# A change to a kernel

A Trainium2 kernel in raw Bass. Each change is traced through the code before it is run; then its result is given, and at the end why.

## The inputs

From the reference program:

~~~python
D_MODEL = 1024
BATCH = 1
SEQ = 256
DEPTH = 2
HEAD_DIM = 64
ROT_DIM = HEAD_DIM // 4
ROPE_THETA = 500000.0
A_HEADS = D_MODEL // HEAD_DIM
A_KV_HEADS = 4
A_GROUP = A_HEADS // A_KV_HEADS
CMP_BLOCK = 32
CMP_STRIDE = 16
CMP_HID = 256
SLC_BLOCK = 64
N_SEL = 16
NSA_WIN = 512
Q_BLOCK = 128
A_Q = A_HEADS * HEAD_DIM
A_KV = A_KV_HEADS * HEAD_DIM
A_SPLITS = tuple(A_Q + i * A_KV for i in range(7))
A_IN = A_Q + 6 * A_KV + 3 * A_HEADS
B_HEADS = D_MODEL // HEAD_DIM
B_KV_HEADS = 2
B_GROUP = B_HEADS // B_KV_HEADS
SWA_WIN = 128
SWA_BLOCK = 128
B_Q = B_HEADS * HEAD_DIM
B_KV = B_KV_HEADS * HEAD_DIM
D_FF = 2816
N_EXPERTS = 8
TOP_K = 2
D_FF_EXPERT = 3584
MOE_BLOCK = 128
N_A_LAYERS = DEPTH // 2
N_B_LAYERS = DEPTH - N_A_LAYERS
N_DENSE = (DEPTH + 1) // 2
N_MOE = DEPTH // 2
ALPHA = (2 * DEPTH) ** 0.25
BETA = (8 * DEPTH) ** -0.25
LN_EPS = 1e-5
NEG = -1e30
FORCE = 1e9
kernel_name = "yoco_nsa_swa_sink_moe_deepnorm"
_drawn_inputs = setup_inputs
def setup_inputs(seed: int = 0) -> dict:
    key = jax.random.key(seed)
    ks = jax.random.split(key, 20)
    f32 = jnp.float32
    nrm = lambda k, shape, s: jax.random.normal(k, shape, f32) * s
    return {
        "x": nrm(ks[0], (BATCH, SEQ, D_MODEL), 1.0),
        "positions": jnp.arange(SEQ, dtype=jnp.int32)[None, :] + jax.random.randint(ks[1], (BATCH, 1), 0, 4096, dtype=jnp.int32),
        "w_in_a": nrm(ks[2], (N_A_LAYERS, D_MODEL, A_IN), D_MODEL ** -0.5),
        "w_out_a": nrm(ks[3], (N_A_LAYERS, A_Q, D_MODEL), BETA * A_Q ** -0.5),
        "cmp_pos": nrm(ks[4], (N_A_LAYERS, 2, CMP_BLOCK, HEAD_DIM), 0.1),
        "cmp_w1": nrm(ks[5], (N_A_LAYERS, 2, CMP_BLOCK * HEAD_DIM, CMP_HID), (CMP_BLOCK * HEAD_DIM) ** -0.5),
        "cmp_w2": nrm(ks[6], (N_A_LAYERS, 2, CMP_HID, HEAD_DIM), CMP_HID ** -0.5),
        "w_kv_shared": nrm(ks[7], (D_MODEL, 2 * B_KV), D_MODEL ** -0.5),
        "w_q_b": nrm(ks[8], (N_B_LAYERS, D_MODEL, B_Q), D_MODEL ** -0.5),
        "w_out_b": nrm(ks[9], (N_B_LAYERS, B_Q, D_MODEL), BETA * B_Q ** -0.5),
        "sinks_b": nrm(ks[10], (N_B_LAYERS, B_HEADS), 0.5),
        "ln_g": 1.0 + nrm(ks[11], (DEPTH, 2, D_MODEL), 0.02),
        "ln_b": nrm(ks[12], (DEPTH, 2, D_MODEL), 0.02),
        "dense_w_in": nrm(ks[13], (N_DENSE, D_MODEL, 2 * D_FF), D_MODEL ** -0.5),
        "dense_w_out": nrm(ks[14], (N_DENSE, D_FF, D_MODEL), BETA * D_FF ** -0.5),
        "moe_router": nrm(ks[15], (N_MOE, D_MODEL, N_EXPERTS), D_MODEL ** -0.5),
        "moe_w_in": nrm(ks[16], (N_MOE, N_EXPERTS, D_MODEL, 2 * D_FF_EXPERT), D_MODEL ** -0.5),
        "moe_w_out": nrm(ks[17], (N_MOE, N_EXPERTS, D_FF_EXPERT, D_MODEL), BETA * D_FF_EXPERT ** -0.5),
    }
def setup_inputs(seed=0):
    import zlib
    import numpy as np
    out = dict(_drawn_inputs(seed))
    spreads = {}
    factors = {'cmp_pos': 3.519, 'sinks_b': 8.0}
    for name, (base, spread) in spreads.items():
        noise = np.random.default_rng([zlib.crc32(name.encode()), seed]).standard_normal(out[name].shape)
        drawn = base * np.exp(spread * noise) if base else spread * noise
        out[name] = __import__('jax').numpy.asarray(drawn.astype(out[name].dtype))
    for name, factor in factors.items():
        out[name] = (out[name] * factor).astype(out[name].dtype)
    return out
~~~

## The kernel

This version passes the check below. Parts that the changes do not touch are left out, as marked.

~~~python
from contextlib import ExitStack
import concourse.bass as bass
from concourse import mybir
from concourse.bass import ds
F32 = mybir.dt.float32
F32R = mybir.dt.float32r
BF16 = mybir.dt.bfloat16
I32 = mybir.dt.int32
ALU = mybir.AluOpType
ACT = mybir.ActivationFunctionType
X = mybir.AxisListType.X
P = 128
SEQ, D, HD = 256, 1024, 64
NT = SEQ // P
DC = D // P
# ... lines 16 to 21 left out
FF, FFE, NE = 2816, 3584, 8
# ... lines 23 to 27 left out
UNIT = 2048
RING = 7
SPLITS = 3
# ... lines 31 to 33 left out
def weight_items():
    items = [("in_a", c, k) for c in (2, 3, 4) for k in range(2)] + [("in_a", 5, 0)]
    items += [("in_a", 0, k) for k in range(2)]
    items += [("cmp", c, k) for k in range(2) for c in range(2)]
    items += [("in_a", 1, k) for k in range(2)]
    items += [("out_a", c, k) for k in range(2) for c in range(2)]
    items += [("dense_in", c, part) for c in range(FF // 256) for part in range(2)]
    items += [("dense_out", 0, k) for k in range(FF // 256)]
    items += [("q_b", 0, k) for k in range(2)] + [("kv", 0, 0)] + [("q_b", 1, k) for k in range(2)]
    items += [("out_b", c, k) for k in range(2) for c in range(2)]
    return items
ITEMS = weight_items()
N_FIRST = len(ITEMS)
AT = {}
# ... lines 48 to 54 stand in the diff
    return max((m for m in range(n) if m % SPLITS == n % SPLITS and not whole(m)), default=-1)
CAP = 96
GROUPS = CAP // 32
HALF = FFE // 2
BLOCK = HALF // 4
CHUNKS = HALF // P
EXPERT = [(kind, half, c) for half in range(2) for kind in "gu" for c in range(DC)]
# ... lines 62 to 64 left out
_ORDER = [(N_FIRST + n) % RING for n in range(RING)] + [7, 8, 10, 11, 12, 13, 14, 15, 9]
# ... lines 66 to 71 left out
LAST_G = [EXPERT.index(("g", half, DC - 1)) for half in range(2)]
# ... lines 73 to 89 left out
JOBS_A = attention_jobs(("11001111x00y11", "001100111111"), 2)
# ... lines 91 to 102 left out
STAGED_A, LATE_A = (4, 6), (6, 8)
# ... lines 104 to 112 left out
N_DENSE = FF // 256
TURNS = {"cmpkv": 2, "slckv": 1, "winkv": 1, "gate": 1, "q0": 2, "q1": 2, "kv": 1, "qb0": 1, "qb1": 1}
def decoder_kernel(nc, x, positions, w_in_a, w_out_a, cmp_pos, cmp_w1, cmp_w2, w_kv_shared, w_q_b, w_out_b,
                   sinks_b, ln_g, ln_b, dense_w_in, dense_w_out, moe_router, moe_w_in, moe_w_out, out):
    ctx = ExitStack()
    with ctx:
        def sb(name, shape, dt=F32):
            return ctx.enter_context(nc.sbuf_tensor(name, shape, dt))
        def sem(name):
            return ctx.enter_context(nc.semaphore(name))
# ... lines 123 to 193 left out
        pre = place(("pre", [P, NT, D], F32))
        lnp, cmp_x = place(("lnp", [P, 2, D], F32), ("cmp_x", [P, 2, CMP_PAIRS, 64], F32))
        hT, slot9 = place(("hT", [P, DC, 2, SEQ], F32R), ("slot9", [P, UNIT], F32))
        hTh, hTl = hT[:, :, 0, :], hT[:, :, 1, :]
        hTf = slot9[:, :].rearrange("p (c n) -> p c n", c=DC)
        arena, arena_r = place(("arena", [P, 12800], F32), ("arena_r", [P, 12800], F32R))
        def room(at, *shape, of=None):
            n = 1
            for x_ in shape:
                n *= x_
            v = (arena if of is None else of)[:, at:at + n]
            names = "abcd"[:len(shape)]
            if len(shape) > 1:
                v = v.rearrange(f"p ({' '.join(names)}) -> p {' '.join(names)}", **dict(zip(names[1:], shape[1:])))
            return v
        qT = room(0, 8, SEQ)
        qrT = room(2048, 8, SEQ)
        kT = room(4096, 2, 2, SEQ)
        vz = room(5120, NT, 2, 2, P)
        stage = room(6656, 2, 1024)
        kcvT = room(8704, 2, 4, SEQ)
        cmp_in = room(10752, 2, CMP_PAIRS, 64)
        hid = room(10752, CMP_HID)
        hidK = room(11264, 2, 4, 32)
        hidV = room(11520, 2, 2, 2, 64)
        vblk = room(12032, 2, 2, P)
        kcbd = room(12544, 2, 2, 32)
        cmp_room = room(11264, 1408)
        pcT = [room(10752, 4, P), room(11264, 4, P)]
# ... lines 223 to 230 stand in the diff
        act = room(1536, GROUPS, BLOCK)
        actT = room(2880, 2, GROUPS, CHUNKS, 32)
        ysb = room(5568, GROUPS, 256)
        pick = room(6336, NT, CAP)
        put = room(6528, NT, GROUPS, P)
        putT = room(7296, GROUPS, NT, P)
        hp = room(2880, NT, DC, P)
        parts = room(4928, NT, P)
        zeros = room(12288, 512)
        slot_at = [ring[:, s, :] for s in range(RING)] + [room(8192, UNIT), room(10240, UNIT), slot9[:, :]]
        slot_at += [t[:, n, :] for t in (whs, wls) for n in range(SPLITS)]
        psum = ctx.enter_context(nc.psum_tensor("bank", [P, 8, 512], F32))
        bank = [psum[:, i, :] for i in range(8)]
# ... lines 244 to 250 left out
        used = sem("used")
# ... lines 252 to 254 left out
        ln_landed = sem("ln_landed")
# ... lines 256 to 262 left out
        turned = sem("turned")
        moved_a = sem("moved_a")
        moved_v = sem("moved_v")
        high = sem("high")
        lowered = sem("lowered")
# ... lines 268 to 286 left out
        summed = sem("summed")
        heads_high = sem("heads_high")
        heads_out = sem("heads_out")
        nident_ready = sem("nident_ready")
        preloaded = sem("preloaded")
        mixed = sem("mixed")
# ... lines 293 to 306 stand in the diff
        tile_routed = sem("tile_routed")
        parts_a = sem("parts_a")
        parts_v = sem("parts_v")
        routed = sem("routed")
        gap_ready = sem("gap_ready")
        gap_exp = sem("gap_exp")
# ... lines 313 to 340 left out
        zeros_ready = sem("zeros_ready")
        zero_filled = sem("zero_filled")
# ... lines 343 to 345 left out
        xb = nc.dram_tensor("xb", [GROUPS * NE * CAP, D], F32)
# ... lines 347 to 350 left out
        q_b = w_q_b[0].rearrange("(c p) (b a n) -> p c b a n", p=P, b=2, a=2)
# ... lines 352 to 356 left out
        def start_item(sp, n):
# ... lines 358 to 368 left out
            elif kind in ("out_a", "out_b"):
                for b in range(2):
                    dst = slot[b * HD:(b + 1) * HD, :].rearrange("p (r n) -> p r n", r=4)
                    cols = slice(512 * c, 512 * c + 512)
                    src = out_a[b, :, k, :, cols] if kind == "out_a" else out_b[b, :, 4 * k:4 * k + 4, cols]
                    sp.dma_start(dst, src).then_inc(sig, 16)
            elif kind == "dense_in":
                at = k * FF + 256 * c
                sp.dma_start(slot.rearrange("p (c n) -> p c n", c=DC), d_in[:, :, at:at + 256]).then_inc(sig, 32)
            elif kind == "dense_out":
                sp.dma_start(slot.rearrange("p (c n) -> p c n", c=2), d_out[:, 2 * k:2 * k + 2, :]).then_inc(sig, 32)
            elif kind == "kv":
                sp.dma_start(slot.rearrange("p (c n) -> p c n", c=DC), kv_w).then_inc(sig, 32)
            else:
                for b in range(2):
                    sp.dma_start(slot.rearrange("p (c b n) -> p c b n", c=4, b=2)[:, :, b, :],
                                 q_b[:, 4 * k:4 * k + 4, b, c, :]).then_inc(sig, 16)
# ... lines 386 to 396 left out
        def slot_of(n):
            return slot_at[n % RING]
# ... lines 399 to 402 left out
        def expert_used(eng, i, k):
            eng.wait_ge(used, N_FIRST + k + 1 + PER_EXPERT * i)
        def moved(eng, n):
            if n >= 0:
                mine = [m for m in range(n + 1) if MOVER[m] == MOVER[n]]
                eng.wait_ge(moved_v if MOVER[n] == "v" else moved_a, len(mine))
        T_X = 0
        T_A = T_X + 4
        first_a = [T_A + sum(TURNS[p[0]] for p in PROJ_A[:j]) for j in range(len(PROJ_A) - NT)]
        T_HID = first_a[-1] + TURNS["q0"]
        T_JA = T_HID + 1
# ... lines 414 to 427 left out
        job_a, late_a, T_H1 = number_turns(T_JA, JOBS_A, LATE_A, TURNS["q1"])
        first_a += late_a
        T_H2 = T_H1 + 4
        T_B = T_H2 + 4
# ... lines 432 to 435 left out
        T_END = T_H3 + 4
# ... lines 437 to 439 left out
        TBANK = [4 + n % 4 if n < first_a[8] else 4 + n % 2 for n in range(T_END)]
        TBANK[first_a[8]:T_HID] = (4, 5, 6, 7)
        MOVER[first_a[6]:first_a[8]] = "vv"
        MOVER[T_HID] = "v"
        for of_jobs, jobs in ((job_a, JOBS_A), (job_b, JOBS_B)):
            for i, job in enumerate(jobs):
                MOVER[of_jobs[i]] = "a" if job[0] == "main" and job[3] and i % 4 in ((0, 2) if jobs is JOBS_A else (0, 1, 2)) else "v"
# ... lines 447 to 453 stand in the diff
        block = ctx.enter_context(nc.Block())
        @block.sync
        def _(sp):
            for tt in range(NT):
                sp.dma_start(h[:, tt, :], x[0, tt * P:tt * P + P, :]).then_inc(x_landed[tt], 16)
# ... lines 459 to 473 left out
            sp.dma_start(sink[:, :], sinks_b[0:1, :].to_broadcast([P, 16])).then_inc(small_landed, 16)
            for n in range(3, N_FIRST):
                if n >= RING and whole(n - RING):
                    sp.wait_ge(used, n - RING + 1)
# ... lines 478 to 480 left out
            def expert_item(i, k, expert, first=False):
# ... lines 482 to 484 left out
                if not first or before >= 0:
                    sp.wait_ge(used, N_FIRST + before + 1 + PER_EXPERT * i)
                elif s < RING:
                    sp.wait_ge(split, halved(max(n for n in range(N_FIRST) if n % RING == s)))
# ... lines 489 to 492 left out
                else:
                    sp.wait_ge(used, N_FIRST)
                if kind == "o":
                    src = e_out[ds(expert, 1), :, half, 2 * c:2 * c + 2, :]
                    dst = slot_at[s].rearrange("p (m n) -> p m n", m=2)
                    sp.dma_start(dst, src.rearrange("e p m n -> (e p) m n")).then_inc(landed[s], 16)
# ... lines 499 to 529 left out
            for n in range(4):
                if n < 2:
                    sp.wait_ge(first_scaled, n + 1)
                else:
                    sp.wait_ge(h_ready, 12 + n - 1)
# ... lines 535 to 538 left out
        def _(pool):
# ... lines 540 to 605 left out
            pool.wait_ge(h_ready, 4)
            pool.memset(zeros, 0.0).then_inc(zeros_ready, 1)
            normalize(JOBS_B, pooled(JOBS_A, len(JOBS_A)))
            pool.wait_ge(h_ready, 12)
            pool.tensor_scalar(pre[:, :, :], h[:, :, :], ALPHA, None, ALU.mult).then_inc(e_added, 1)
            pool.wait_ge(zero_filled, 16 * 2)
# ... lines 612 to 628 left out
            for q in range(2):
                cols = slice(512 * q, 512 * q + 512)
                pool.wait_ge(pre_scaled, q + 1)
                pool.tensor_tensor(h[:, 0, cols], pre[:, 0, cols], lnp[:, 1, cols], ALU.add).then_inc(first_scaled, 1)
        @block.scalar
        def _(act_e):
            def load_norm(k):
                for part, src in enumerate((ln_g, ln_b)):
                    act_e.dma_start(lnp[:, part, :], src[k // 2, k % 2:k % 2 + 1, :].to_broadcast([P, D]))\
                         .then_inc(ln_landed, 16)
            n_round = [0]
            def split_weights(upto):
                upto = min(upto, N_FIRST)
                for n in range(n_round[0], upto):
                    if whole(n):
                        continue
                    act_e.wait_ge(landed[n % RING], 32 * (n // RING + 1))
                    if n >= SPLITS:
                        act_e.wait_ge(used, halves_last(n) + 1)
                    size = size_of(n)
                    act_e.activation(wh[:, n % SPLITS, 0:size], slot_of(n)[:, 0:size], ACT.Copy).then_inc(rounded, 1)
                n_round[0] = max(n_round[0], upto)
            def turn_h(first, tt):
                for q in range(2):
                    n = 2 * tt + q
                    act_e.wait_ge(turned, first + n + 1)
# ... lines 655 to 660 stand in the diff
            turn_h(T_X, 1)
            act_e.wait_ge(landed[0], 32)
            act_e.activation(wh[:, 0, 1024:UNIT], ring[:, 0, 1024:UNIT], ACT.Copy).then_inc(rounded, 1)
            n_round[0] = 1
            split_weights(SPLITS + 1)
            act_e.wait_ge(trig_in, 1)
# ... lines 667 to 670 left out
            act_e.activation(router32[:, :, 0:NE], router[:, :, :], ACT.Copy).then_inc(router_wide, 1)
            act_e.wait_ge(ident_ready, 1)
            act_e.activation(nident[:, :], ident[:, :], ACT.Copy, scale=-1.0).then_inc(nident_ready, 1)
            def stage_part(j, proj, base, nturn, last):
                kind, _, tt, w = proj[j]
                if j == len(proj) - NT:
                    act_e.wait_ge(late_done, 1 if proj is PROJ_A else 2)
                else:
                    act_e.wait_ge(used, last[j // NT] + 1)
                src = bank[out_bank(proj, j)]
                s = stage[:, j % 2, :]
                if j >= 2:
                    act_e.wait_ge(turned, nturn[j - 2] + TURNS[proj[j - 2][0]])
                if kind == "cmpkv":
                    act_e.activation(s.rearrange("p (g a d) -> p g a d", g=8, a=2)[:, :, 0, :],
                                     src[:, :].rearrange("p (g d) -> p g d", g=8), ACT.Copy).then_inc(staged_a, 1)
# ... lines 687 to 707 left out
            def copy_projection(eng, n, p, t):
                kind, _, tt, _ = p
                eng.wait_ge(turned, n + 1)
                src = bank[TBANK[n]]
                cols = slice(tt * P, tt * P + P)
                if kind == "cmpkv":
                    act_e.activation(kcvT[0:64, t, :, cols], src[0:64, :].rearrange("p (g n) -> p g n", g=4), ACT.Copy)
                    lo = 1 if tt == 0 else 0
                    act_e.activation(kcvT[64:128, t, :, tt * P + lo - 1:tt * P + P - 1],
                                     src[64:128, :].rearrange("p (g n) -> p g n", g=4)[:, :, lo:], ACT.Copy)\
                         .then_inc(moved_a, 1)
                elif kind in ("slckv", "winkv"):
                    act_e.activation(kT[:, :, int(kind == "winkv"), cols],
                                     src[:, 0:256].rearrange("p (g n) -> p g n", g=2), ACT.Copy).then_inc(moved_a, 1)
                elif kind in ("q0", "q1"):
                    pb = int(kind[-1])
                    act_e.activation((qrT if t else qT)[:, 4 * pb:4 * pb + 4, cols],
                                     src[:, :].rearrange("p (g n) -> p g n", g=4), ACT.Copy, scale=SCALE)\
                         .then_inc(moved_a, 1)
                elif kind == "kv":
                    act_e.activation(kT[:, 0, 0, cols], src[:, 0:P], ACT.Copy).then_inc(moved_a, 1)
                else:
                    pb = int(kind[-1])
                    act_e.activation(qrT[:, 4 * pb:4 * pb + 4, cols],
                                     src[:, :].rearrange("p (g n) -> p g n", g=4), ACT.Copy, scale=SCALE)\
                         .then_inc(moved_a, 1)
            def projections(proj, base, first, last, upto):
                for m in range(upto):
# ... lines 736 to 741 left out
                    if m == 1 and proj is PROJ_A:
                        act_e.wait_ge(cmp_sum, 1)
                        act_e.activation(cmp_x[:, :, :, :], cmp_in, ACT.Copy).then_inc(cmp_high, 1)
# ... lines 745 to 750 left out
            act_e.wait_ge(used, n_cmp + 1)
# ... lines 752 to 774 left out
            def attention(jobs, base, mbase, of_jobs, n_out, acc_base, swa, along):
                accs = acc_base
                at = ROUND_B if swa else ROUND_A
                def move_turned(i):
                    if LAG <= i < len(jobs) + LAG and MOVER[of_jobs[i - LAG]] == "a":
                        n = of_jobs[i - LAG]
                        m = mains(jobs, i - LAG)
                        act_e.wait_ge(turned, n + 1)
                        if m >= TURNED:
                            act_e.wait_ge(summed, mbase + m - TURNED + 1)
                        act_e.activation(pT[:, m % TURNED, :], bank[TBANK[n]][:, :], ACT.Copy).then_inc(moved_a, 1)
                for i in range(len(jobs) + LAG_V + 1):
# ... lines 787 to 795 left out
                    if i < len(jobs):
# ... lines 797 to 801 left out
                        else:
                            if i > LAG:
                                act_e.wait_ge(turned, of_jobs[i - LAG - 1] + 1)
# ... lines 805 to 814 left out
                    if i - len(jobs) in (1, 2):
                        preload(i - len(jobs) + 1, i - len(jobs) - 1, 1)
                    if i > LAG_V:
                        _, pb, _, tt, _, _, _, _, closes = jobs[i - LAG_V - 1]
                        if closes:
                            act_e.wait_ge(summed, mbase + mains(jobs, i - LAG_V))
                            act_e.activation(hTh[:, 4 * pb:4 * pb + 4, tt * P:tt * P + P],
                                             bank[6 + tt][:, :].rearrange("p (r n) -> p r n", r=4),
                                             ACT.Copy).then_inc(heads_high, 1)
                            accs += 1
# ... lines 825 to 833 stand in the diff
            def permute(tt):
                act_e.wait_ge(h_ready, 8 + 2 * tt + 2)
                act_e.activation(hp[:, tt, :, :], h[:, tt, :].rearrange("p (q c) -> p c q", c=DC), ACT.Copy).then_inc(permuted, 1)
            def turn_part(q, tt):
                act_e.wait_ge(turned, T_H3 + 2 * tt + q + 1)
                act_e.activation(hTf[:, 4 * q:4 * q + 4, tt * P:tt * P + P],
                                 bank[TBANK[T_H3 + 2 * tt + q]][:, :].rearrange("p (c n) -> p c n", c=4), ACT.Copy)\
                     .then_inc(h_turned_a, 1)
            def norm_part(k, first):
                def root(tt):
                    act_e.wait_ge(var_ready, NT * k + tt + 1)
                    act_e.activation(std[:, tt, 0:1], std[:, tt, 1:2], ACT.Sqrt).then_inc(std_ready, 1)
                root(0)
                if k == 3:
                    act_e.wait_ge(root_inverted, 1)
# ... lines 849 to 855 stand in the diff
                        turn_part(q, 0)
                root(1)
                if k == 2:
                    act_e.wait_ge(tile_routed, 1)
                    act_e.activation(parts[:, 0, :], bank[0][:, 0:P], ACT.Copy).then_inc(parts_a, 1)
                    permute(0)
# ... lines 862 to 908 stand in the diff
            for tt in range(NT):
                take_turned(len(PROJ_B) - 2 * NT + tt, PROJ_B, first_b)
            attention(JOBS_B, len(JOBS_A), mains(JOBS_A, len(JOBS_A)), job_b, AT["out_b"], 4, True, along_b)
            split_weights(N_FIRST)
            norm_part(2, T_H3)
# ... lines 914 to 916 left out
            act_e.activation(xgT[:, 0:4, :], bank[2][:, 0:4 * CAP].rearrange("p (c n) -> p c n", c=4), ACT.Copy)\
# ... lines 918 to 921 left out
            def gate_half(i, half):
# ... lines 923 to 927 left out
                for s in range(GROUPS):
                    act_e.activation(act[:, s, :], bank[s][:, 0:BLOCK], ACT.Silu).then_inc(e_silu, 1)
            def base(tt, j):
                act_e.activation(bank[4 * tt + j][:, 0:256], pre[:, tt, 256 * j:256 * j + 256], ACT.Copy).then_inc(preloaded, 1)
            def expert_step(i, last=False):
# ... lines 933 to 953 left out
                else:
                    act_e.activation(ysb[:, 0:2, :], bank[6][:, :].rearrange("p (s n) -> p s n", s=2), ACT.Copy)
                    act_e.activation(ysb[:, 2, :], bank[7][:, 0:256], ACT.Copy).then_inc(e_y, 1)
# ... lines 957 to 961 left out
        def _(pe):
# ... lines 963 to 969 left out
            def product(out_, lhs, rhs, start, stop):
                (lh, ll), (rh, rl) = lhs, rhs
                pe.matmul(out_, lh, rh, start=start, stop=False, skip_group_check=True)
                pe.matmul(out_, ll, rh, start=False, stop=False, skip_group_check=True)
                return pe.matmul(out_, lh, rl, start=False, stop=stop, skip_group_check=True)
            def both(n, depth, size=UNIT):
                return [part(n, tile, size).rearrange("p (c n) -> p c n", c=depth) for tile in (wh, wl)]
            def turn(n, sources):
# ... lines 978 to 986 left out
                ins.then_inc(turned, 1)
# ... lines 988 to 992 left out
            def keep_warm(b, n, square=identb):
                for _ in range(n):
                    pe.matmul(bank[b][:, :].rearrange("p (k n) -> p k n", n=P), square[:, :],
                              square[:, :].rearrange("p (k n) -> p k n", k=1).to_broadcast([P, 4, P]), start=True, stop=True)
# ... lines 997 to 1001 left out
            def project_part(m, proj, n, first_item, tt):
# ... lines 1003 to 1005 left out
                wts = both(n, depth, DC * w if w < 256 else UNIT)
# ... lines 1007 to 1011 left out
                if tt == NT - 1:
                    ins.then_inc(used, 1)
# ... lines 1014 to 1020 left out
            def project_first():
                for tt in range(NT):
                    pe.wait_ge(high, 2 * tt + 1)
# ... lines 1024 to 1046 left out
                ins.then_inc(used, 1)
# ... lines 1048 to 1059 left out
            def project_gates(n):
                ready(n)
                wts = both(n, DC, DC * 48)
# ... lines 1063 to 1138 left out
            def along_a(i):
# ... lines 1140 to 1145 left out
                if i == 2:
                    there = bank[TBANK[T_HID]]
# ... lines 1148 to 1166 left out
            def attention(jobs, base, mbase, of_jobs, acc_base, n_out, along, late, late_at, mix_at, first):
                for i in range(len(jobs) + LAG_V):
# ... lines 1169 to 1220 left out
                    if LAG <= i < len(jobs) + LAG:
                        j = i - LAG
                        if by_pool(jobs[j]):
                            pe.wait_ge(normed, (0 if jobs is JOBS_A else pooled(JOBS_A, len(JOBS_A))) + pooled(jobs, j + 1))
                        else:
                            pe.wait_ge(normed_v, base - (0 if jobs is JOBS_A else pooled(JOBS_A, len(JOBS_A)))
# ... lines 1227 to 1264 left out
            def mix_part(n0, k, half, tt):
                n = n0 + 2 * k + half
                if half and k == 0:
                    pe.wait_ge(preloaded, (0 if n0 == AT["out_a"] else 6) + tt + 1)
                if tt == 0:
                    ready(n)
                wts = both(n, 4)
# ... lines 1272 to 1275 left out
                if tt == NT - 1:
                    ins.then_inc(used, 1)
# ... lines 1278 to 1284 left out
            def next_h(k, first, tt):
                for n in range(2 * tt, 2 * tt + 2):
                    pe.wait_ge(h_ready, 4 * k + n + 1)
                    q = n % 2
                    before = [m for m in range(first + n) if TBANK[m] == TBANK[first + n]]
                    if before:
                        moved(pe, before[-1])
                    for c in range(4):
                        ins = pe.matmul(bank[TBANK[first + n]][:, c * P:c * P + P],
# ... lines 1294 to 1303 stand in the diff
            def route(tt):
                pe.wait_ge(router_wide, 1)
                for c in range(DC):
                    if c == 0:
                        pe.wait_ge(h_turned_a, 2 * tt + 1)
                    elif c == 4 and tt:
# ... lines 1310 to 1313 left out
                    ins = pe.matmul(bank[0][32 * j:32 * j + 32, tt * P:tt * P + P], router32[:, c, :],
                                    hTf[:, c, tt * P:tt * P + P], start=(tt == 0 and c < 4), stop=(c >= 4),
                                    skip_group_check=True)
                ins.then_inc(tile_routed, 1)
            def add_parts():
                for tt in range(NT):
                    pe.wait_ge((parts_a, parts_v)[tt], 1)
                    ins = pe.matmul(bank[4][:, tt * NE:tt * NE + NE], parts[:, tt, :], quads[:, :], start=True, stop=True,
                                    skip_group_check=True)
                ins.then_inc(routed, 1)
            moved(pe, T_HID - 1)
            moved(pe, T_HID - 2)
# ... lines 1326 to 1365 stand in the diff
                    [(c, tt) for tt in range(NT) for c in range(N_DENSE - 2, N_DENSE)]:
# ... lines 1367 to 1387 stand in the diff
            next_h(1, T_H2, 1)
            keep_warm(3, 2)
            moved(pe, T_H2 + 2)
            project_part(0, PROJ_B, FIRST_B[0], FIRST_B[0], 1)
            moved(pe, T_H2 + 1)
            project_part(0, PROJ_B, LAST_B[0], FIRST_B[0], 0)
            moved(pe, T_H2 + 3)
# ... lines 1395 to 1460 left out
            def expert_step(i, last=False, first=False):
# ... lines 1462 to 1465 left out
                for k, (kind, half, c) in enumerate(EXPERT):
# ... lines 1467 to 1494 left out
                    ins.then_inc(used, 1)
# ... lines 1496 to 1510 left out
        def _(dve):
# ... lines 1512 to 1517 left out
            def split_weights(upto):
                upto = min(upto, N_FIRST)
                for n in range(n_split[0], upto):
                    if whole(n):
                        continue
                    dve.wait_ge(rounded, halved(n))
                    size = size_of(n)
                    dve.tensor_tensor(wl[:, n % SPLITS, 0:size], slot_of(n)[:, 0:size],
                                      wh[:, n % SPLITS, 0:size].bitcast(F32), ALU.subtract).then_inc(split, 1)
                n_split[0] = max(n_split[0], upto)
# ... lines 1528 to 1535 left out
            def turn_h(first, tiles=range(NT)):
                for n in [2 * tt + q for tt in tiles for q in range(2)]:
# ... lines 1538 to 1542 left out
                    there = (slice(None), slice(4 * q, 4 * q + 4), slice(tt * P, tt * P + P))
# ... lines 1544 to 1590 left out
            def stage_part(j, proj, base, nturn):
# ... lines 1592 to 1609 left out
                elif kind in ("q0", "q1"):
                    dst = s[:, 512:1024].rearrange("p (r b d) -> p b r d", r=4, b=2)
# ... lines 1612 to 1702 left out
            def attention(jobs, base, mbase, of_jobs, n_out, swa, heads, along):
                at = SPLIT_B if swa else SPLIT_A
                for i in range(len(jobs) + LAG_V + 1):
                    if i in at:
                        split_weights(n_out + (1 if swa else 3) + at.index(i))
                    if i < len(jobs):
# ... lines 1709 to 1712 left out
                        if kind == "cmp":
                            step(dve.tensor_reduce(mxc[:, tt, :], sc, X, ALU.max))
                            if i > LAG:
                                dve.wait_ge(turned, of_jobs[i - LAG - 1] + 1)
                            dve.tensor_tensor(ex[i % (LAG + 1)].rearrange("p (k n) -> p k n", n=w), sc,
                                              mxc[:, tt, :].rearrange("p (k n) -> p k n", n=1).to_broadcast([P, 16, w]),
                                              ALU.subtract).then_inc(shifted, 1)
# ... lines 1720 to 1727 left out
                    if 1 <= i <= len(jobs):
# ... lines 1729 to 1731 left out
                        if kind == "cmp":
# ... lines 1733 to 1738 left out
                            dve.tensor_tensor(e, e, sumc[:, tt, :].rearrange("p (k n) -> p k n", n=1).to_broadcast([P, 16, w]),
                                              ALU.mult).then_inc(normed_v, 1)
                        else:
# ... lines 1742 to 1753 left out
                            else:
                                step(ins)
                                e = ex[(i - 1) % (LAG + 1)].rearrange("p (k n) -> p k n", n=w)
                                dve.tensor_tensor(e, e, rg[:, r8, 0:n4].rearrange("p (k n) -> p k n", n=1)
                                                  .to_broadcast([P, n4, w]), ALU.mult).then_inc(normed_v, 1)
                    if LAG <= i < len(jobs) + LAG and MOVER[of_jobs[i - LAG]] == "v":
# ... lines 1760 to 1762 left out
                        dve.wait_ge(turned, n + 1)
                        if kind == "cmp":
                            dve.tensor_copy(pcT[tt].rearrange("p g n -> p (g n)"), bank[TBANK[n]][:, :]).then_inc(moved_v, 1)
                        else:
                            if m >= TURNED:
                                dve.wait_ge(summed, mbase + m - TURNED + 1)
                            dve.tensor_copy(pT[:, m % TURNED, :], bank[TBANK[n]][:, :]).then_inc(moved_v, 1)
# ... lines 1770 to 1778 left out
                    if i > LAG_V and jobs[i - LAG_V - 1][8]:
# ... lines 1780 to 1782 left out
                        there = (slice(None), slice(4 * pb, 4 * pb + 4), slice(tt * P, tt * P + P))
                        dve.tensor_tensor(hTl[there], bank[6 + tt][:, :].rearrange("p (r n) -> p r n", r=4),
                                          hTh[there].bitcast(F32), ALU.subtract).then_inc(heads_out, 1)
# ... lines 1786 to 1793 left out
            def center(tt, sums):
                dve.wait_ge(dve_step, n_step[0])
                step(dve.bn_aggr(mv[:, tt, :], stats[:, tt, 0:len(sums), :].rearrange("p a b -> p (a b)")))
                dve.tensor_scalar(std[:, tt, 1:2], mv[:, tt, 1:2], LN_EPS, None, ALU.add).then_inc(var_ready, 1)
# ... lines 1798 to 1801 left out
            def scale(k, tt):
                dve.wait_ge(std_ready, NT * k + tt + 1)
                step(dve.reciprocal(std[:, tt, 1:2], std[:, tt, 0:1]))
                for q in range(2):
                    cols = slice(512 * q, 512 * q + 512)
                    dve.scalar_tensor_tensor(out=h[:, tt, cols], in0=pre[:, tt, cols], scalar=std[:, tt, 1:2],
                                             in1=lnp[:, 1, cols], op0=ALU.mult, op1=ALU.add).then_inc(h_ready, 1)
            def norm(k, banks, mixes, after, first, whole):
                split_weights(after + 2)
                dve.wait_ge(ln_landed, 32 * (k + 1))
                for tt in range(NT):
                    sums = []
                    for half in range(2):
                        if tt == 0:
                            dve.wait_ge(mixed, mixes + half + 1)
                        elif half:
                            dve.wait_ge(used, after + 1)
                        elif k == 1:
                            dve.wait_ge(mixed, mixes + 3)
                        else:
                            dve.wait_ge(used, after)
                        b = banks[half][tt]
                        if half in whole:
                            chained(dve.bn_stats(stats[:, tt, half, :], bank[b][:, :]))
                            sums.append((512 * half, bank[b][:, :]))
                        else:
                            add_mix(b, tt, half)
# ... lines 1829 to 1861 stand in the diff
                take_turned(len(PROJ_B) - 2 * NT + tt, PROJ_B, first_b)
            attention(JOBS_B, len(JOBS_A), mains(JOBS_A, len(JOBS_A)), job_b, AT["out_b"], True, 4, along_b)
            split_weights(N_FIRST)
            norm(2, ((0, 1), (2, 3)), 5, AT["out_b"] + 3, T_H3, (1,))
            def build_pick():
                for tt in range(NT):
# ... lines 1868 to 1870 left out
            dve.wait_ge(turned, T_H3 + 4)
            dve.tensor_copy(hTf[:, 4:8, P:2 * P], bank[TBANK[T_H3 + 3]][:, :].rearrange("p (c n) -> p c n", c=4))\
# ... lines 1873 to 1875 left out
            best, pick1, rest, pick2, sel, gw, tmp, highest = (lg[:, k, :, :] for k in range(8))
# ... lines 1877 to 1903 left out
            dve.tensor_tensor(gap, highest[:, :, 1:2], highest[:, :, 0:1], ALU.subtract).then_inc(gap_ready, 1)
# ... lines 1905 to 1928 left out
            dve.tensor_copy(xgT[:, 4:8, :], bank[3][:, 0:4 * CAP].rearrange("p (c n) -> p c n", c=4)).then_inc(e_x, 1)
# ... lines 1930 to 1962 left out
            def sum_rows():
                dve.wait_ge(e_added, 1)
                for tt in range(NT):
                    dve.wait_ge(found, 32 * tt + 32)
                    for nth in range(2):
                        for half in range(2):
# ... lines 1969 to 1971 left out
                            dve.scalar_tensor_tensor(out=pre[:, tt, cols], in0=h[:, nth, cols], scalar=there_g[:, nth, tt, :],
                                                     in1=pre[:, tt, cols], op0=ALU.mult, op1=ALU.add).then_inc(summed_rows, 1)
            def expert_step(i, last=False):
# ... lines 1975 to 1984 left out
                if last:
                    expert_used(dve, i, PER_EXPERT - 1)
                    dve.wait_ge(y_stored, 64 * i + 1)
                    dve.tensor_scalar(ysb[:, 2, :], bank[7][:, 0:256], gate_slot[:, 2:3], None, ALU.mult).then_inc(e_scaled_2, 1)
# ... lines 1989 to 2026 left out
~~~

## The check

Each version is built for the chip and then run in the instruction-level simulator with its race detector on. The run must end, and the outputs must be finite and agree with the reference within bounds. A version can fail by a data race, a semaphore race, a deadlock, NaN or inf, wrong values, a read of memory that it has not written, or a refusal by the build. The simulator fills memory that was never written with NaN and refuses most reads of bytes that still belong to an earlier tile. The race detector takes semaphore waits and drains, with what follows from them, as order. Queue order serves between TensorE's matmuls and transposes, except in the row-tile case below; on another engine it does not order a compute instruction's write after an earlier compute instruction's read, whatever the distance. It also counts as data races, when nothing orders them, two engines on one PSUM bank and 32-partition quadrant, reads included; two matmuls from different row tiles of one tiling mode into one bank and quadrant; and two Pool instructions in which different Q7 cores both read or both write the same 16 partitions, the cores being counted from each operand's start partition. A wait on an engine's compute instruction covers its earlier compute instructions. Most reads of SBUF or PSUM bytes last written under another tensor's name are refused, padding included.

## Change 1, to the kernel above

~~~diff
--- before.py
+++ after.py
@@ -48,7 +48,7 @@
 for _n, (_kind, _, _) in enumerate(ITEMS):
     AT.setdefault(_kind, _n)
 def whole(n):
-    return n < N_FIRST and ITEMS[n][0] == "cmp"
+    return n < N_FIRST and ITEMS[n][0] in ("cmp", "dense_in", "dense_out")
 def halved(n):
     return sum(1 for m in range(n + 1) if not whole(m))
 def halves_last(n):
@@ -223,8 +223,7 @@
         ex = [room(8704 + 512 * k, 512) for k in range(LAG)] + [room(6144, 512)]
         pT = pre[:, :, :].rearrange("p t d -> p (t d)")[:, 0:512 * TURNED]\
             .rearrange("p (k n) -> p k n", n=512)
-        actTh = room(0, FF // P, SEQ, of=arena_r)
-        actTl = room(5632, FF // P, SEQ, of=arena_r)
+        act_dense = room(0, FF // P, SEQ)
         silu = room(11264, 2, 512)
         xgT = room(0, DC, CAP)
         xg = room(768, GROUPS, 256)
@@ -293,14 +292,8 @@
         var_ready = sem("var_ready")
         std_ready = sem("std_ready")
         h_ready = sem("h_ready")
-        gate_copied = sem("gate_copied")
-        up_copied = sem("up_copied")
-        gate_summed = sem("gate_summed")
-        up_summed = sem("up_summed")
         silu_ready = sem("silu_ready")
         act_ready = sem("act_ready")
-        act_high = sem("act_high")
-        act_low = sem("act_low")
         router_wide = sem("router_wide")
         h_turned_a = sem("h_turned_a")
         h_turned_v = sem("h_turned_v")
@@ -447,7 +440,7 @@
         MOVER[late_a[0]:late_a[0] + 2] = "av"
         MOVER[late_a[1]:late_a[1] + 2] = "av"
         MOVER[late_b[0]], MOVER[late_b[1]] = "av"
-        for first, banks, movers in ((T_X, (4, 5, 6, 7), "vvvv"), (T_H1, (4, 5, 6, 7), "aavv"),
+        for first, banks, movers in ((T_X, (4, 5, 6, 7), "vvvv"), (T_H1, (4, 5, 6, 7), "aaav"),
                                      (T_H2, (0, 1, 4, 6), "aavv"), (T_H3, (4, 5, 6, 7), "aavv")):
             MOVER[first:first + 4] = movers
             TBANK[first:first + 4] = banks
@@ -655,6 +648,11 @@
                     act_e.activation(hTh[:, 4 * q:4 * q + 4, tt * P:tt * P + P],
                                      bank[TBANK[first + n]][:, :].rearrange("p (c n) -> p c n", c=4), ACT.Copy)\
                          .then_inc(high, 1)
+            def turn_plain(q, tt):
+                act_e.wait_ge(turned, T_H1 + 2 * tt + q + 1)
+                act_e.activation(hTf[:, 4 * q:4 * q + 4, tt * P:tt * P + P],
+                                 bank[TBANK[T_H1 + 2 * tt + q]][:, :].rearrange("p (c n) -> p c n", c=4), ACT.Copy)\
+                     .then_inc(moved_a, 1)
             turn_h(T_X, 0)
             act_e.wait_ge(first_landed, 16)
             act_e.activation(wh[:, 0, 0:1024], ring[:, 0, 0:1024], ACT.Copy).then_inc(half_rounded, 1)
@@ -825,9 +823,9 @@
             def preload(b, tt, half):
                 act_e.activation(bank[b][:, :], h[:, tt, 512 * half:512 * half + 512], ACT.Copy, scale=ALPHA)\
                      .then_inc(preloaded, 1)
-            def move_low(first, k):
+            def move_low(first):
                 for q in range(2):
-                    act_e.wait_ge(lowered, 2 * k + q + 1)
+                    act_e.wait_ge(lowered, q + 1)
                     act_e.activation(hTl[:, 4 * q:4 * q + 4, 0:P],
                                      bank[TBANK[first + q]][:, :].rearrange("p (c n) -> p c n", c=4), ACT.Copy)\
                          .then_inc(moved_a, 1)
@@ -849,7 +847,10 @@
                     for q in range(2):
                         cols = slice(512 * q, 512 * q + 512)
                         act_e.activation(pre[:, 0, cols], pre[:, 0, cols], ACT.Copy, scale=std[:, 0, 1:2]).then_inc(pre_scaled, 1)
-                if k < 2:
+                if k == 0:
+                    for q in range(2):
+                        turn_plain(q, 0)
+                elif k == 1:
                     turn_h(first, 0)
                 elif k == 2:
                     for q in range(2):
@@ -862,47 +863,33 @@
                     turn_part(0, 1)
                     permute(1)
                     load_norm(k + 1)
-                elif k < 2:
-                    move_low(first, k)
-                    if k:
-                        split_weights((AT["q_b"], N_FIRST)[k - 1] + 2)
+                elif k == 0:
+                    turn_plain(0, 1)
+                    load_norm(k + 1)
+                elif k == 1:
+                    move_low(first)
+                    split_weights(AT["q_b"] + 2)
                     turn_h(first, 1)
                     load_norm(k + 1)
             attention(JOBS_A, 0, 0, job_a, AT["out_a"], 0, False, along_a)
             split_weights(AT["out_a"] + 5)
             norm_part(0, T_H1)
-            for c in range(N_DENSE + 1):
-                if c < N_DENSE:
-                    n = AT["dense_in"] + 2 * c
-                    gated, up = silu[:, c % 2, :], pre[:, c % 2, 0:512]
-                    halves = "p (j n) -> p j n"
-                    split_weights(n + SPLITS)
-                    act_e.wait_ge(used, n + 1)
-                    if c >= 2:
-                        act_e.wait_ge(act_low, c - 1)
-                    act_e.activation(gated.rearrange(halves, j=2), psum[:, 0:2, 0:256], ACT.Copy).then_inc(gate_copied, 1)
-                    split_weights(n + 1 + SPLITS)
-                    act_e.wait_ge(gate_summed, c + 1)
-                    act_e.activation(gated, gated, ACT.Silu).then_inc(silu_ready, 1)
-                    if c == 2:
-                        moved(act_e, T_H1 + 3)
-                        for half in range(2):
-                            for tt in range(NT):
-                                preload(4 + 2 * half + tt, tt, half)
-                    if c == 3:
-                        act_e.wait_ge(zeros_ready, 1)
-                        for half in range(2):
-                            act_e.dma_start(xb.rearrange("(s p) n -> p s n", p=P)[:, :, 512 * half:512 * half + 512],
-                                            zeros.rearrange("p (s n) -> p s n", s=1).to_broadcast([P, GROUPS * NE * CAP // P, 512]))\
-                                 .then_inc(zero_filled, 16)
-                if c >= 1:
-                    act_e.wait_ge(act_ready, c)
-                    act_e.activation(actTh[:, 2 * c - 2:2 * c, :],
-                                     silu[:, (c - 1) % 2, :].rearrange("p (a n) -> p a n", a=2), ACT.Copy)\
-                         .then_inc(act_high, 1)
-                if c < N_DENSE:
-                    act_e.wait_ge(used, n + 2)
-                    act_e.activation(up.rearrange(halves, j=2), psum[:, 2:4, 0:256], ACT.Copy).then_inc(up_copied, 1)
+            for c in range(N_DENSE):
+                act_e.wait_ge(used, AT["dense_in"] + 2 * c + 1)
+                if c >= 2:
+                    act_e.wait_ge(act_ready, c - 1)
+                act_e.activation(silu[:, c % 2, :], bank[2 * (c % 2)][:, :], ACT.Silu).then_inc(silu_ready, 1)
+                if c == 2:
+                    moved(act_e, T_H1 + 3)
+                    for half in range(2):
+                        for tt in range(NT):
+                            preload(4 + 2 * half + tt, tt, half)
+                if c == 3:
+                    act_e.wait_ge(zeros_ready, 1)
+                    for half in range(2):
+                        act_e.dma_start(xb.rearrange("(s p) n -> p s n", p=P)[:, :, 512 * half:512 * half + 512],
+                                        zeros.rearrange("p (s n) -> p s n", s=1).to_broadcast([P, GROUPS * NE * CAP // P, 512]))\
+                             .then_inc(zero_filled, 16)
             split_weights(AT["dense_out"] + N_DENSE + 1)
             norm_part(1, T_H2)
             projections(PROJ_B, len(PROJ_A), first_b, LAST_B, 2)
@@ -1294,10 +1281,10 @@
                                         h[:, tt, (4 * q + c) * P:(4 * q + c + 1) * P], ident[:, :], is_transpose=True,
                                         start=(c == 0), stop=(c == 3), skip_group_check=True)
                     ins.then_inc(turned, 1)
-            def lower_h(k, first):
+            def lower_h(first):
                 pe.wait_ge(nident_ready, 1)
                 for q in range(2):
-                    pe.wait_ge(high, 4 * (k + 1) + q + 1)
+                    pe.wait_ge(high, 4 + q + 1)
                     pe.matmul(bank[TBANK[first + q]][:, :].rearrange("p (c n) -> p c n", c=4), nident[:, :],
                               hTh[:, 4 * q:4 * q + 4, 0:P], start=False, stop=True, skip_group_check=True)\
                       .then_inc(lowered, 1)
@@ -1326,40 +1313,25 @@
             attention(JOBS_A, 0, 0, job_a, 0, AT["out_a"], along_a, late_a_turn, LATE_A, MIX_A, T_JA)
             mix_out(AT["out_a"], 4)
             next_h(0, T_H1, 0)
-            keep_warm(7, 1)
-            lower_h(0, T_H1)
-            keep_warm(7, 7)
+            keep_warm(7, 8)
             next_h(0, T_H1, 1)
             keep_warm(3, 2)
             for c in range(N_DENSE):
                 for gu in range(2):
-                    if c >= 1:
-                        pe.wait_ge((gate_summed, up_summed)[gu], c)
                     n = AT["dense_in"] + 2 * c + gu
+                    if c >= 2:
+                        pe.wait_ge((silu_ready, act_ready)[gu], c - 1)
                     ready(n)
-                    wts = both(n, DC)
+                    wts = slot_of(n).rearrange("p (c n) -> p c n", c=DC)
                     for j in range(2):
-                        main, rest = (bank[2 * gu + j][:, 256 * n_:256 * n_ + 256] for n_ in range(2))
-                        if c == 0 and gu == 0 and j == 0:
-                            for k in range(DC):
-                                if k % 4 == 0:
-                                    pe.wait_ge(high, 4 + 3 + k // 4)
-                                for t, dst in zip(wts, (main, rest)):
-                                    pe.matmul(dst, t[:, k, 0:P], hTh[:, k, :], start=(k == 0 and t is wts[0]),
-                                              stop=(k == DC - 1 and t is wts[0]), skip_group_check=True)
-                            for k in range(DC):
-                                if k % 4 == 0:
-                                    moved(pe, T_H1 + k // 4)
-                                    moved(pe, T_H1 + 2 + k // 4)
-                                pe.matmul(rest, wts[0][:, k, 0:P], hTl[:, k, :], start=False, stop=(k == DC - 1),
-                                          skip_group_check=True)
-                            continue
                         for k in range(DC):
-                            pe.matmul(bank[2 * gu + j], wts[0][:, k, P * j:P * j + P],
-                                      hT[:, k, :, :].rearrange("p a n -> p (a n)"), start=(k == 0), stop=False,
-                                      skip_group_check=True)
-                            ins = pe.matmul(rest, wts[1][:, k, P * j:P * j + P], hTh[:, k, :], start=False,
-                                            stop=(k == DC - 1), skip_group_check=True)
+                            if n == AT["dense_in"] and j == 0 and k % 4 == 0:
+                                moved(pe, T_H1 + k // 4)
+                                moved(pe, T_H1 + 2 + k // 4)
+                            for s in range(4):
+                                ins = pe.matmul(bank[2 * (c % 2) + gu][32 * s:32 * s + 32, SEQ * j:SEQ * j + SEQ],
+                                                wts[:, k, P * j + 32 * s:P * j + 32 * s + 32], hTf[:, k, :],
+                                                start=(j == 0 and k == 0), stop=(j == 1 and k == DC - 1), skip_group_check=True)
                     ins.then_inc(used, 1)
             pe.wait_ge(preloaded, 2 + 4)
             for c, tt in [(c, tt) for c in range(N_DENSE - 2) for tt in range(NT)] +\
@@ -1367,21 +1339,22 @@
                 n = AT["dense_out"] + c
                 if tt == 0:
                     ready(n)
-                    pe.wait_ge(act_low, c + 1)
-                wts = both(n, 2)
+                    pe.wait_ge(act_ready, c + 1)
+                wts = slot_of(n).rearrange("p (c n) -> p c n", c=2)
                 for half in range(2):
                     for j in range(2):
-                        ins = product(bank[4 + 2 * half + tt][:, :],
-                                      [t[:, 2 * c + j, tt * P:tt * P + P] for t in (actTh, actTl)],
-                                      [t[:, j, 512 * half:512 * half + 512] for t in wts],
-                                      False, (c == N_DENSE - 1 and j == 1))
+                        for s in range(4):
+                            ins = pe.matmul(bank[4 + 2 * half + tt][32 * s:32 * s + 32, :],
+                                            act_dense[:, 2 * c + j, tt * P + 32 * s:tt * P + 32 * s + 32],
+                                            wts[:, j, 512 * half:512 * half + 512], start=False,
+                                            stop=(c == N_DENSE - 1 and j == 1), skip_group_check=True)
                     if tt == NT - 1 and half == 1:
                         ins.then_inc(used, 1)
                     elif c == N_DENSE - 1:
                         ins.then_inc(mixed, 1)
             next_h(1, T_H2, 0)
             keep_warm(3, 1)
-            lower_h(1, T_H2)
+            lower_h(T_H2)
             out_banks_free(0, len(PROJ_A))
             moved(pe, T_H2)
             project_part(0, PROJ_B, FIRST_B[0], FIRST_B[0], 0)
@@ -1829,33 +1802,20 @@
                             sums.append((512 * half, pre[:, tt, 512 * half:512 * half + 512]))
                     center(tt, sums)
                     scale(k, tt)
-                if k < 2:
+                if k == 0:
+                    dve.wait_ge(turned, first + 4)
+                    dve.tensor_copy(hTf[:, 4:8, P:2 * P], bank[TBANK[first + 3]][:, :].rearrange("p (c n) -> p c n", c=4))\
+                       .then_inc(moved_v, 1)
+                elif k == 1:
                     turn_h(first)
             attention(JOBS_A, 0, 0, job_a, AT["out_a"], False, 0, along_a)
             split_weights(AT["out_a"] + 4)
             norm(0, ((0, 1), (2, 3)), 0, AT["out_a"] + 3, T_H1, (1,))
-            for c in range(N_DENSE + 1):
-                if c < N_DENSE:
-                    n = AT["dense_in"] + 2 * c + 1
-                    gated, up = silu[:, c % 2, :], pre[:, c % 2, 0:512]
-                    halves = "p (j n) -> p j n"
-                    split_weights(n - 1 + SPLITS)
-                    dve.wait_ge(gate_copied, c + 1)
-                    dve.tensor_tensor(gated.rearrange(halves, j=2), gated.rearrange(halves, j=2), psum[:, 0:2, 256:512], ALU.add)\
-                       .then_inc(gate_summed, 1)
-                    split_weights(n + SPLITS)
-                if c >= 1:
-                    dve.wait_ge(act_high, c)
-                    there = (slice(None), slice(2 * c - 2, 2 * c), slice(None))
-                    dve.tensor_tensor(actTl[there], silu[:, (c - 1) % 2, :].rearrange("p (a n) -> p a n", a=2),
-                                      actTh[there].bitcast(F32), ALU.subtract).then_inc(act_low, 1)
-                if c < N_DENSE:
-                    dve.wait_ge(up_copied, c + 1)
-                    dve.tensor_tensor(up.rearrange(halves, j=2), up.rearrange(halves, j=2), psum[:, 2:4, 256:512], ALU.add)\
-                       .then_inc(up_summed, 1)
-                    dve.wait_ge(silu_ready, c + 1)
-                    dve.wait_ge(up_summed, c + 1)
-                    dve.tensor_tensor(gated, gated, up, ALU.mult).then_inc(act_ready, 1)
+            for c in range(N_DENSE):
+                dve.wait_ge(silu_ready, c + 1)
+                dve.wait_ge(used, AT["dense_in"] + 2 * c + 2)
+                dve.tensor_tensor(act_dense[:, 2 * c:2 * c + 2, :], silu[:, c % 2, :].rearrange("p (a n) -> p a n", a=2),
+                                  bank[2 * (c % 2) + 1][:, :].rearrange("p (a n) -> p a n", a=2), ALU.mult).then_inc(act_ready, 1)
             norm(1, ((4, 5), (6, 7)), 2, AT["dense_out"] + N_DENSE - 1, T_H2, (0, 1))
             projections(PROJ_B, len(PROJ_A), first_b, LAST_B, 2)
             for tt in range(NT):
~~~

### Trace

**Step 1. The diff, hunk by hunk.**
- `whole(n)` now includes `dense_in` and `dense_out`. It touches `halved`, `halves_last`, `split`, `rounded`, and the wl/wh slots.
- `actTh` and `actTl` (arena_r) become `act_dense`, `room(0, 22, 256)`, arena floats 0..5631.
- Eight semaphores are removed, and `silu_ready` and `act_ready` stay.
- MOVER for T_H1 goes from "aavv" to "aaav", with banks 4..7.
- ACT gets `turn_plain`, which writes `hTf` (slot9) and increments `moved_a`.
- `move_low(first)` and `lower_h(first)` lose their k.
- ACT `norm_part` has new branches for k == 0: two plain turns, then after `root(1)` one more turn and `load_norm(k + 1)`.
- The ACT dense loop has one Silu from bank 0 or 2 per c.
- The PE dense_in and dense_out use fp32 matmuls in four column strips.
- DVE `norm` for k == 0 copies one quarter of `hTf`, and its dense loop is one multiply.

**Step 2. Item numbers and splits.** The list gives cmp at 9..12, out_a at 15..18, dense_in at 19..40, dense_out at 41..51, q_b from 52, and N_FIRST = 61. `halved(52)` is 9 + 2 + 4 + 1 = 16. ACT rounds item 52 after `used` >= `halves_last(52)` + 1 = 17, since 16 % 3 = 52 % 3 = 1. Item 52 lands once item 45 is used, and PE gets there without anything more from ACT, because all silu work and preloads precede `split_weights(53)`. The last seven items are not whole, so the expert fetch's `split` wait has a real target. No cycle shows. The body of `ready` is left out, so its branch for whole items cannot be read.

**Step 3. Turn counts.** `turn_plain(0, 0)`, `(1, 0)` and `(0, 1)` increment `moved_a` for T_H1, +1 and +2, and DVE increments `moved_v` for +3. That matches "aaav". `high` now has 4 from T_X and then 4 from T_H2. `lower_h` waits for 4 + q + 1, and `lowered` starts at zero, so `move_low` waits for q + 1: consistent. DVE's own wait on `high` inside `turn_h` is left out.

**Step 4. hTf.** slot9 shares its place with hT. Are readers of the heads in hT finished before `hTf` is written? `turned` at T_H1 + 1 comes from a PE instruction issued after the out_a matmuls, and matmuls complete in order, so yes. All four quarters are written under slot9: tile 0 q0 and q1, tile 1 q0 by ACT, tile 1 q1 by DVE. PE at n == 19, j == 0, k == 0 waits `moved` for T_H1 and T_H1 + 2, and at k == 4 for T_H1 + 1 and + 3. Every byte is covered.

**Step 5. dense_in in PSUM.** For c = 0 the banks are 0 and 1, for c = 1 they are 2 and 3, and c = 2 returns to 0 and 1. Strip s starts at j == 0, k == 0 and clears its quadrant over the whole bank. At j == 1 the bits of columns 256..511 are clear, so the first write overwrites and the rest accumulate. Old readers of banks 0..3 are DVE's norm reads, which precede `h_ready` 3, and that precedes the `moved` wait on T_H1 + 2. Column strips of one row tile may share a bank.

**Step 6. Reuse of banks and silu.** At c = 2, gate waits `silu_ready` >= 1 and up waits `act_ready` >= 1, the readers of banks 0 and 1. ACT at c = 2 waits `act_ready` >= 1 before rewriting `silu` slot 0. At c = 10 the values are 9 and 9, readers of c = 8. DVE waits for `silu_ready` 11 and `used` 19 + 20 + 2 = 41 at the end. Its multiply has one PSUM input and one SBUF input, which is legal.

**Step 7. dense_out.** PE waits `act_ready` >= c + 1 and `preloaded` >= 6. Banks 4..7 were filled by fp32 transposes that set their bits, so matmuls with start=False add onto the ACT preload. This agrees with the Trainium skill's PSUM page. `preload` comes after `moved(act_e, T_H1 + 3)`, and ACT's own reads of the other three banks are covered by its wait for `used`, since PE waits `moved` for those turns at n == 19. Closed.

**Step 8. What does `load_norm` rely on?** It issues two DMAs over all of `lnp[:, part, :]`, with no wait of its own. The last reader of lnp for norm 0 is DVE `scale(0, 1)`:
`in1=lnp[:, 1, cols]` with `.then_inc(h_ready, 1)`, for q = 0 and then q = 1. These bring `h_ready` to 3 and 4. Before the change ACT ran `turn_h(first, 1)`, which waits for `turned` T_H1 + 3 and T_H1 + 4. The second of these comes after PE's wait for `h_ready` 4, so both reads of lnp were done.

**Step 9. The same walk in the new code.** ACT now runs `turn_plain(0, 1)`: `act_e.wait_ge(turned, T_H1 + 2 + 0 + 1)`, that is T_H1 + 3, and then `load_norm(1)`. PE's `next_h(0, T_H1, 1)` at n = 2 waits `h_ready` >= 3, runs four transposes and increments `turned` to T_H1 + 3. Only at n = 3 does it wait for `h_ready` 4. So ACT's chain reaches back only to DVE's q = 0 instruction. DVE's q = 1 instruction, which reads `lnp[:, 1, 512:1024]`, is later on its queue and not covered.

**Step 10. Does another wait close it?** `root(1)` waits `var_ready` 2, which precedes `scale(0, 1)`. `moved(pe, before[-1])` at n = 2 concerns an earlier turn. For k == 2 the branch has `permute(1)`, whose `h_ready` wait is 8 + 2 + 2 = 12, covering both halves. The k == 0 branch has nothing like that; the first wait on T_H1 + 3 being moved is at c == 2, after the DMA is issued. The DMA write of part 1 is therefore unordered with the DVE read. The skill's DMA page says that waits take place on the issuing sequencer before dispatch, so the order has to come from ACT, and it is missing.

**Step 11. Weighing.** The counters, banks, flags and `hTf` coverage hold in the printed lines. The lost wait on `h_ready` 4 before `load_norm(1)` holds for every schedule as missing order, even if the DVE read usually finishes first in time, so values would probably be right. The left-out `ready` and DVE `turn_h` are smaller doubts. The forecast is a data race on lnp, between the DMA of the next norm's parameters and DVE's last `scalar_tensor_tensor` of norm 0.

Verdict before the run: it fails with a data race (chance of passing: 6 in 100).

### Result

The version failed with a data race.

~~~text
RaceCondition: Single-core race (core 0)
WRITE(lnp_56) without proper synchronization with prior op READ(lnp_56) which is DVE instruction #245, but this WRITE is only synchronized with DVE instructions through #244. The current op is SDMA packets on HWDGE queue of Activation (qActDynamicHW) engines 0,1,2,3,4,5,6,7,8,9,10,11,12,13,14,15 (#3 on engine 0).
Prior Instruction I-12039 : DVE TensorScalarPtr out=[dt.float32@h_54_set+1536:[[2048, 128], [1, 512]]] in=[dt.float32@pre_55_set+1536:[[2048, 128], [1, 512]], dt.float32@std_set+3:[[4, 128], [1, 1]], dt.float32@lnp_56_set+1536:[[2048, 128], [1, 512]]] op0=AluOpType.mult reverse0=False op1=AluOpType.add reverse1=False apply_transpose=False is_tensor_scalar_addr=False is_scalar_tensor_tensor=True is_tensor_tensor_scan=False negate_second_output=False  update:S[h_ready]++1
Current Instruction I-1460 : ACT DMACopy out=[dt.float32@lnp_56_set+1024:[[2048, 128], [1, 1024]]] in=[dt.float32@in_ln_b_dram_set+1024:[[0, 128], [1, 1024]]] queue=qActDynamicHW mode=Copy oob_is_err=True cce_op=AluOpType.bypass single_packet=False ant_dge_precooked=True  update:S[ln_landed]+=16
~~~

## Trying a fix

Step 9 found it. DVE instruction #245, reading `lnp_56_set+1536`, is `scale(0, 1)` at q = 1; the Activation DMA writing part 1 from +1024 is ordered only through #244, q = 0. The k == 0 branch must wait for `h_ready` 4 before `load_norm(k + 1)`.

~~~diff
--- before.py
+++ after.py
@@ -866,4 +866,5 @@
                 elif k == 0:
                     turn_plain(0, 1)
+                    act_e.wait_ge(h_ready, 4)
                     load_norm(k + 1)
                 elif k == 1:
~~~

DVE's fourth `h_ready` increment follows its last read of both halves of `lnp`, so the DMA is then ordered. That increment needs only `std_ready` 2, which ACT gives in `root(1)` before the new wait, so no cycle arises and no count changes. The remaining risk is a fault that the race hid: the left-out body of `ready` for whole items, or DVE's `turn_h` and its wait on `high`. A pass is likely. Chance of passing: 85 in 100.

The patched version passed the check.

The pass confirms that the added wait closes the race and hides no second fault that the check can see; the patched version was not run on a chip. It cures the fault and gives up only the chance to issue the reload before the last read ends. Norm 0's waits for `ln_landed`, `mixed` and `used` come before `var_ready` 2, for which `root(1)` waits, so they are met before ACT reaches the new wait. The branches for k == 1 and k == 2 already wait far enough.

## Why change 1 failed

The deciding rule is in the check's text: semaphore waits and drains, with what follows from them, count as order. In the passing kernel `turn_h(first, 1)` made ACT wait for both turns of tile 1, which put its reload behind both halves of the read. The change leaves the last turn to DVE alone, and that wait went with it.

On a chip nothing orders the two either, since by the DMA page any wait happens on the issuing sequencer before dispatch. The read would likely finish before data lands, but nothing ensures it; this was not run on a chip.

The trace in hindsight. The forecast was right, and steps 8 to 10 decided it.

One step is false. Step 1 says "Eight semaphores are removed"; the diff deletes six: `gate_copied`, `up_copied`, `gate_summed`, `up_summed`, `act_high` and `act_low`. Nothing later depends on it.

Steps 2 and 3 rest partly on the left-out body of `ready` and DVE's left-out waits in `turn_h`. The failing run does not settle these. The patched version passed with that code unchanged, which settles them as far as the check goes.

To carry over. When a change hands one of an engine's turns to another engine, recheck what the removed wait also ordered, here a reload of `lnp` by DMA, and confirm that the remaining waits still reach the last read of those bytes.
